# A change to a kernel

A Trainium2 kernel in Tile. Each change is traced through the code before it is run; then its result is given, and at the end why.

## The inputs

From the reference program:

~~~python
D_MODEL = 1024
BATCH = 1
SEQ = 512
DEPTH = 1
DEC_BATCH = 8
DEC_SEQ = 1
PAST_LEN = 4096
PAGE_SIZE = 128
D_POOL = D_MODEL // 2
POOL_WINDOWS = (2, 4, 8, 16)
POOL_GROUPS = len(POOL_WINDOWS)
POOL_GW = D_POOL // POOL_GROUPS
POOL_STATE = max(POOL_WINDOWS) - 1
D_RNN = D_MODEL
RNN_HEADS = 8
RNN_HD = D_RNN // RNN_HEADS
CONV_WIDTH = 4
LRU_C = 8.0
D_CHUNK = D_MODEL // 2
CHUNK = 128
CHUNK_GROUPS = 4
CHUNK_GW = D_CHUNK // CHUNK_GROUPS
N_BRANCH = 3
D_FF = 3 * D_MODEL
FFN_CONV = 3
EPS = 1e-6
IN_COLS = D_POOL + 2 * D_RNN + 2 * D_CHUNK + N_BRANCH * D_MODEL
IN_SPLITS = (D_POOL, D_POOL + D_RNN, D_POOL + 2 * D_RNN, D_POOL + 2 * D_RNN + 2 * D_CHUNK)
kernel_name = 'hybrid_pool_rglru_chunkmlp_decode_step'
_first_inputs = setup_inputs
_narrow_inputs = setup_inputs
~~~

The reference program's inputs, by name, type and shape:

~~~text
x_prompt: float32 [1, 512, 1024]
x_sample: float32 [8, 1, 1024]
state_pool: float32 [1, 8, 15, 512]
state_rnn_conv: float32 [1, 8, 3, 1024]
state_rnn_h: float32 [1, 8, 1024]
state_ffn_conv: float32 [1, 8, 2, 3072]
norm1_g: float32 [1, 1024]
w_in: float32 [1, 1024, 6656]
pool_w: float32 [1, 4, 128, 128]
pool_scale: float32 [1, 512]
rnn_conv_w: float32 [1, 4, 1024]
rnn_conv_b: float32 [1, 1024]
lru_wa: float32 [1, 8, 128, 128]
lru_ba: float32 [1, 1024]
lru_wx: float32 [1, 8, 128, 128]
lru_bx: float32 [1, 1024]
lru_lambda: float32 [1, 1024]
chunk_vnorm_g: float32 [1, 512]
chunk_ws: float32 [1, 4, 128, 128]
chunk_bs: float32 [1, 4, 128]
w_pa: float32 [1, 512, 1024]
w_pb: float32 [1, 1024, 1024]
w_pc: float32 [1, 512, 1024]
w_o: float32 [1, 1024, 1024]
norm2_g: float32 [1, 1024]
ffn_wg: float32 [1, 1024, 3072]
ffn_wu: float32 [1, 1024, 3072]
ffn_conv_w: float32 [1, 3, 3072]
ffn_conv_b: float32 [1, 3072]
ffn_wd: float32 [1, 3072, 1024]
final_norm_g: float32 [1024]
~~~

## The kernel

This version passes the check below. Lines that stand in the diff are not repeated here, as marked.

~~~python
# ... lines 1 to 4 stand in the diff
import concourse.tile as tile
from concourse import mybir
from concourse._compat import with_exitstack
F32 = mybir.dt.float32
F32R = mybir.dt.float32r
AF = mybir.ActivationFunctionType
ALU = mybir.AluOpType
PSUM = bass.MemoryType.PSUM
P = 128
D = 1024
SEQ = 512
NS = 8
T = SEQ + NS
TH = T // 2
KD = D // P
DP = 512
DC = 512
FF = 3 * D
# ... lines 23 to 29 stand in the diff
_PARAMS = [
    ("g1", 8), ("rcw", 32), ("rcb", 8), ("ba", 8), ("bx", 8), ("lam", 8), ("psc", 4), ("gv", 4),
    ("g2", 8), ("fcw", 72), ("fcb", 24), ("gf", 8), ("ws0", 4), ("bs0", 4),
]
PCOL, _o = {}, 0
for _n, _c in _PARAMS:
    PCOL[_n] = (_o, _c)
    _o += _c
NPAR = _o
S_H, S_RC, S_FF, S_PL = 0, 64, 64 + 192, 64 + 192 + 384
NSTATE = S_PL + 480
@with_exitstack
def trunk_kernel(ctx: ExitStack, tc: tile.TileContext, t: dict, o: dict):
    nc = tc.nc
    v, s, g, te = nc.vector, nc.scalar, nc.gpsimd, nc.tensor
    const = ctx.enter_context(tc.tile_pool(name="const", bufs=1))
    wp = ctx.enter_context(tc.tile_pool(name="wp", bufs=2))
    ap_ = ctx.enter_context(tc.tile_pool(name="act", bufs=1))
    pp = ctx.enter_context(tc.tile_pool(name="pp", bufs=4, space=PSUM))
    ctx.enter_context(tc.manual_schedule())
    def A(name, dt=F32, w=T):
        return ap_.tile([P, 536], dt, name=name, tag="a", bufs=NA)[:, :w]
    def PS(name):
        return pp.tile([P, 2, 512], F32, name=name, tag="ps")
    def acc(ps):
        return ps[:, :, :TH]
    def two(x):
# ... lines 57 to 227 stand in the diff
        v.scalar_tensor_tensor(l, x, sc_, f(h), op0=ALU.mult, op1=ALU.subtract)
        return h, l
    def square_add(a, x, name):
        q = A(name)
        s.activation(q, x, AF.Square)
        if a is None:
# ... lines 234 to 281 stand in the diff
        def conv():
            y = A(f"bc{j}")
            d["bc"] = y
            s.activation(y[:, :SEQ], ext[:, 0:SEQ], AF.Identity, scale=pc("rcw", j), bias=pc("rcb", j))
            for r in range(1, 4):
                v.scalar_tensor_tensor(y[:, :SEQ], ext[:, r:r + SEQ], pc("rcw", 8 * r + j), y[:, :SEQ],
# ... lines 288 to 318 stand in the diff
            h = A(f"h{j}")
            hs[j] = h
            v.tensor_tensor_scan(h[:, :SEQ], a[:, :SEQ], b[:, :SEQ], 0.0, op0=ALU.mult, op1=ALU.add)
# ... lines 322 to 426 stand in the diff
    def vtrans(c):
        ps = PS("vt")
        for k in range(4):
            te.transpose(ps[:, 0, k * P:(k + 1) * P], vt[k][:, c * P:(c + 1) * P], ident)
        vtok[c] = A(f"vtok{c}", w=512)
        s.activation(vtok[c], ps[:, 0, :], AF.Copy)
    def vmix(k):
        ps = PS("vm")
        for c in range(4):
            te.matmul(ps[:, 0, c * P:(c + 1) * P], vtok[c][:, k * P:(k + 1) * P], wsT[:, k, :], start=True, stop=True)
        m = A(f"mix{k}")
# ... lines 438 to 554 stand in the diff
}
def _layout(w):
    w = {k: np.asarray(a) for k, a in w.items()}
    con = np.ascontiguousarray
    def feat(a):
        return np.moveaxis(a.reshape(*a.shape[:-1], -1, P), -1, 0)
    def cols(a, nk, cw):
        n = a.shape[1] // cw
# ... lines 563 to 579 stand in the diff
    spread = lambda a: np.broadcast_to(a[None], (P, 4))
    r["par"] = con(np.concatenate([
        feat(w["norm1_g"][0]), feat(w["rnn_conv_w"][0]).reshape(P, 32), feat(w["rnn_conv_b"][0]),
        feat(w["lru_ba"][0]), feat(w["lru_bx"][0]), feat(w["lru_lambda"][0]), feat(w["pool_scale"][0]),
        feat(w["chunk_vnorm_g"][0]), feat(w["norm2_g"][0]), feat(w["ffn_conv_w"][0]).reshape(P, 72),
        feat(w["ffn_conv_b"][0]), feat(w["final_norm_g"]), spread(w["chunk_ws"][0][:, 0, 0]),
        spread(w["chunk_bs"][0][:, 0]),
    ], 1))
    sp, sr, sh, sf = (w[n][0] for n in ("state_pool", "state_rnn_conv", "state_rnn_h", "state_ffn_conv"))
    r["sts"] = con(np.concatenate([
        feat(sh).transpose(0, 2, 1).reshape(P, 64), feat(sr).transpose(0, 3, 2, 1).reshape(P, 192),
        feat(sf).transpose(0, 3, 2, 1).reshape(P, 384), feat(sp).transpose(0, 3, 1, 2).reshape(P, 480),
    ], 1))
    r["state_pool"], r["state_rnn_conv"], r["state_ffn_conv"] = con(sp), con(sr), con(sf)
    return r
def _results(r):
    y = r["y"].transpose(2, 1, 0).reshape(T, D)
    out, so = {}, 0
    for n, a, b in (("pool", 4, 23), ("rc", 8, 11), ("h", 8, 9), ("ff", 24, 10), ("cv", 4, 8)):
        q = r["small"][:, so:so + a * b].reshape(P, a, b)
        out[n] = q.transpose(2, 1, 0).reshape(b, a * P)
        so += a * b
    def state(n, rows, old):
        q = out[n]
        new = np.concatenate([r[old], q[rows:, None, :]], 1) if old else q[rows:]
        return q[None, None, :rows], new[None]
    pool = state("pool", 15, "pool_old")
    rconv = state("rc", 3, "rconv_old")
    ffn = state("ff", 2, "ffn_old")
    con = np.ascontiguousarray
    return tuple(con(a) for a in (
        y[None, :SEQ], y[SEQ:, None], *pool, *rconv, out["h"][None, :1], out["h"][None, 1:], *ffn,
        out["cv"][None, :, None, :],
    ))
def kernel(**inputs):
    import concourse.bacc as _bacc
    import concourse.tile as _tile
    from concourse.bass_utils import run_bass_kernel_spmd as _run
    nc = _bacc.Bacc("TRN2", target_bir_lowering=False, num_devices=1)
    arrays = {f"in_{n}": a for n, a in _layout(inputs).items()}
    t = {n[3:]: nc.dram_tensor(n, a.shape, F32, kind="ExternalInput").ap() for n, a in arrays.items()}
    o = {n: nc.dram_tensor(f"out_{n}", shape, F32, kind="ExternalOutput").ap() for n, shape in _OUTS.items()}
    with _tile.TileContext(nc) as tc:
        trunk_kernel(tc, t, o)
    r = _run(nc, [arrays], core_ids=[0])
    return _results({n: r.results[0][f"out_{n}"] for n in _OUTS})
~~~

## The check

Each version is built for the chip and then run in the instruction-level simulator with its race detector on. The run must end, and the outputs must be finite and agree with the reference within bounds. A version can fail by a data race, a semaphore race, a deadlock, NaN or inf, wrong values, a read of memory that it has not written, or a refusal by the build. The simulator fills memory that was never written with NaN and refuses most reads of bytes that still belong to an earlier tile. Tile gives a tile its slot at its first write; tiles of one tag take their slots in the order in which the code first writes them, while other ready work may be reordered; a deadlock over slots is found when the kernel is built.

## Change 1, to the kernel above

~~~diff
--- before.py
+++ after.py
@@ -1,4 +1,3 @@
-from collections import deque
 from contextlib import ExitStack
 import numpy as np
 import concourse.bass as bass
@@ -23,7 +22,6 @@
 MF = FF // P
 HALF = MF // 2
 KW = 6
-CW = 256
 EPS = 1e-6
 WINDOWS = (2, 4, 8, 16)
 T_A, T_BX, T_BG, T_U, T_V, T_GA, T_GB, T_GC = 0, 4, 12, 20, 24, 28, 36, 44
@@ -57,171 +55,162 @@
         return x.rearrange("p (h c) -> p h c", h=2)
     def f(x):
         return x.bitcast(F32)
-    xT = []
-    for k in range(KD):
-        x = A(f"x{k}")
-        nc.sync.dma_start(x, t["x"][:, k, :])
-        xT.append(x)
+    xT = [A(f"x{k}") for k in range(KD)]
     par = const.tile([P, NPAR], F32, name="par")
     nc.scalar.dma_start(par, t["par"])
     sts = const.tile([P, NSTATE], F32, name="sts")
-    nc.gpsimd.dma_start(sts, t["sts"])
     wsT = const.tile([P, 4, P], F32, name="wsT")
-    nc.gpsimd.dma_start(wsT, t["wsT"])
     bsb = const.tile([P, 4, P], F32, name="bsb")
-    nc.gpsimd.dma_start(bsb.rearrange("p g i -> p (g i)"), t["bs"].partition_broadcast(P))
     def pc(n, i=0, m=1):
         c = PCOL[n][0] + i
         return par[:, c:c + m]
-    chunks = []
     class Chunk:
-        def __init__(self, src, nk, cols):
-            self.src, self.nk, self.cols, self.n = src, nk, cols, nk * cols
-            chunks.append(self)
-        def load(self):
-            self.raw = wp.tile([P, 2048], F32, name="raw", bufs=3)
-            nc.sync.dma_start(self.raw[:, :self.n], self.src)
-        def split(self, parts=1):
-            self.h = wp.tile([P, 2048], F32R, name="wh", bufs=3)
-            self.l = wp.tile([P, 2048], F32R, name="wl", bufs=3)
-            st = self.n // parts
-            for i in range(parts):
-                q = slice(i * st, (i + 1) * st)
-                s.activation(self.h[:, q], self.raw[:, q], AF.Copy)
-                v.tensor_sub(self.l[:, q], self.raw[:, q], f(self.h[:, q]))
-        def w(self, k, c):
-            a = k * self.cols + c * P
-            return self.h[:, a:a + P], self.l[:, a:a + P]
-    def mm(ps, w, x, first, last):
+        def __init__(self, src, nk, nt=1, tag="", size=1024):
+            self.src, self.nk, self.nt, self.tag, self.size = src, nk, nt, tag, size
+            self.n = nk * nt * P
+        def load(self, parts=(0, None)):
+            if not hasattr(self, "raw"):
+                self.raw = wp.tile([P, self.size], F32, name="raw" + self.tag, bufs=2 if self.tag else RAW)
+            q = slice(parts[0] * P, parts[1] * P if parts[1] else self.n)
+            nc.sync.dma_start(self.raw[:, q], self.src[:, q])
+        def high(self, parts=(0, None)):
+            if not hasattr(self, "h"):
+                self.h = wp.tile([P, self.size], F32R, name="wh" + self.tag, bufs=2 if self.tag else HS)
+            q = slice(parts[0] * P, parts[1] * P if parts[1] else self.n)
+            s.activation(self.h[:, q], self.raw[:, q], AF.Copy)
+        def low(self, parts=(0, None)):
+            if not hasattr(self, "l"):
+                self.l = wp.tile([P, self.size], F32R, name="wl" + self.tag, bufs=2 if self.tag else LS)
+            q = slice(parts[0] * P, parts[1] * P if parts[1] else self.n)
+            v.tensor_sub(self.l[:, q], self.raw[:, q], f(self.h[:, q]))
+        def w(self, k, a=0):
+            c = (k * self.nt + a) * P
+            return self.h[:, c:c + P], self.l[:, c:c + P]
+    def mm(ps, w, x, first, last, halves=(0, 1)):
         ops = ((w[0], x[0]), (w[0], x[1]), (w[1], x[0]))
         for n, (ww, xx) in enumerate(ops):
-            for h in range(2):
+            for h in halves:
                 te.matmul(ps[:, h, :TH], ww, xx[:, h * TH:(h + 1) * TH],
                           start=first and n == 0, stop=last and n == 2)
-    bg = deque()
-    def run_bg(n):
-        for _ in range(n):
-            if bg:
-                bg.popleft()()
-    nxt = [0, 0]
-    def prefetch(i):
-        while nxt[0] <= min(i + 3, len(chunks) - 1):
-            chunks[nxt[0]].load()
-            nxt[0] += 1
-        while nxt[1] <= min(i + 1, len(chunks) - 1):
-            chunks[nxt[1]].split(4 if nxt[1] == 0 else 1)
-            nxt[1] += 1
-    def proj(c, X, post, nbg=3, late=0):
-        i = chunks.index(c)
-        prefetch(i)
-        nt, nk = c.cols // P, c.nk
-        if late:
-            pss = [PS("pj") for _ in range(nt)]
-            for a in range(nt):
-                for k in range(nk - late):
-                    mm(pss[a], c.w(k, a), X[k], k == 0, False)
-            for a in range(nt):
-                for k in range(nk - late, nk):
-                    mm(pss[a], c.w(k, a), X[k], False, k == nk - 1)
-                post(a, pss[a])
-                run_bg(nbg)
-        else:
-            for a in range(nt):
-                ps = PS("pj")
-                for k in range(nk):
-                    mm(ps, c.w(k, a), X[k], k == 0, k == nk - 1)
-                post(a, ps)
-                run_bg(nbg)
-    c_lru = Chunk(t["lru"], 16, P)
-    c_bx = [Chunk(t["w_in"][(T_BX + 2 * i) // 2], KD, CW) for i in range(4)]
-    chunks.remove(c_lru)
-    chunks.insert(2, c_lru)
-    c_a = [Chunk(t["w_in"][(T_A + 2 * i) // 2], KD, CW) for i in range(2)]
-    c_pw = Chunk(t["pool_w"], 4, P)
-    c_ga, c_pa, c_v, c_u, c_gc, c_pc = [], [], [], [], [], []
-    for i in range(4):
-        c_ga.append(Chunk(t["w_in"][(T_GA + 2 * i) // 2], KD, CW))
-        c_pa.append(Chunk(t["w_pa"][i], 4, CW))
-    for i in range(2):
-        c_v.append(Chunk(t["w_in"][(T_V + 2 * i) // 2], KD, CW))
-    for i in range(2):
-        c_u.append(Chunk(t["w_in"][(T_U + 2 * i) // 2], KD, CW))
-    for i in range(4):
-        c_gc.append(Chunk(t["w_in"][(T_GC + 2 * i) // 2], KD, CW))
-        c_pc.append(Chunk(t["w_pc"][i], 4, CW))
-    c_bg = [Chunk(t["w_in"][(T_BG + 2 * i) // 2], KD, CW) for i in range(4)]
-    c_gb = [Chunk(t["w_in"][(T_GB + 2 * i) // 2], KD, CW) for i in range(4)]
-    c_pb = [Chunk(t["w_pb"][i], KD, CW) for i in range(4)]
-    c_wo = [Chunk(t["w_o"][i], KD, CW) for i in range(4)]
-    c_ff = []
-    for p in range(2):
-        gu, dn = [], []
-        for i in range(HALF // 2):
-            gu.append((Chunk(t["wg"][p * HALF // 2 + i], KD, CW), Chunk(t["wu"][p * HALF // 2 + i], KD, CW)))
-        for i in range(4):
-            dn.append([Chunk(t["wd"][p, i, q], KW, CW) for q in range(2)])
-        c_ff.append((gu, dn))
-    chunks[0].load()
-    chunks[1].load()
-    nxt[0] = 2
+    now = [0.0]
+    later = []
+    def after(n, fn):
+        later.append((now[0] + n, len(later) + done[0], fn))
+    done = [0]
+    def run_later(until):
+        while later and min(later)[0] <= until:
+            e = min(later)
+            later.remove(e)
+            done[0] += 1
+            e[2]()
+    def chain(n, fns):
+        for i, fn in enumerate(fns):
+            if fn:
+                after(n + i, fn)
+    jobs, order = [], []
+    def job(parts, post, pre=None, halves=(0, 1)):
+        jobs.append((parts, post, pre, halves))
+        for c, _, _ in parts:
+            if c not in order:
+                order.append(c)
+    def run_jobs():
+        ahead = [(LOADS, "raw", Chunk.load), (HLEAD, "h", Chunk.high), (LLEAD, "l", Chunk.low)]
+        at = [0] * 3
+        for parts, post, pre, halves in jobs:
+            if pre:
+                pre()
+            i = max(order.index(c) for c, _, _ in parts)
+            for n, (lead, what, fn) in enumerate(ahead):
+                while at[n] <= min(i + lead, len(order) - 1):
+                    if not hasattr(order[at[n]], what):
+                        fn(order[at[n]])
+                    at[n] += 1
+            ps = PS("pj")
+            n, tot = 0, sum(c.nk for c, _, _ in parts)
+            for c, a, X in parts:
+                for k in range(c.nk):
+                    mm(ps, c.w(k, a), X(k), n == 0, n == tot - 1, halves)
+                    n += 1
+            now[0] += tot / 8 * len(halves) / 2
+            post(ps)
+            run_later(now[0] + 1e-6)
+        run_later(1e9)
+    def win(i):
+        return Chunk(t["w_in"][i], KD)
+    c_lru = [Chunk(t["lru"][i], 4, 1, "q", 512) for i in range(4)]
+    c_pw = Chunk(t["pool_w"], 4, 1, "q", 512)
     ones = const.tile([P, 1], F32, name="ones")
     g.memset(ones, 1.0)
     ident = const.tile([P, P], F32, name="ident")
     g.memset(ident, 1.0)
     g.affine_select(out=ident, in_=ident, compare_op=ALU.is_equal, fill=0.0, base=0,
                     pattern=[[-1, P]], channel_multiplier=1)
-    g.affine_select(out=wsT, in_=wsT, compare_op=ALU.is_ge, fill=0.0, base=0,
-                    pattern=[[0, 4], [1, P]], channel_multiplier=-1)
-    rc = const.tile([P, 16], F32, name="rc")
-    g.iota(rc, pattern=[[1, 16]], base=1, channel_multiplier=0, allow_small_or_imprecise_dtypes=True)
-    v.reciprocal(rc, rc)
+    onesr = const.tile([P, P], F32R, name="onesr")
+    v.tensor_copy(onesr, ones.to_broadcast([P, P]))
     small = const.tile([P, 4 * 23 + 8 * 11 + 8 * 9 + 24 * 10 + 4 * 8], F32, name="small")
     so, views = 0, {}
     for n, a, b in (("pool", 4, 23), ("rc", 8, 11), ("h", 8, 9), ("ff", 24, 10), ("cv", 4, 8)):
         views[n] = small[:, so:so + a * b].rearrange("p (a b) -> p a b", b=b)
         so += a * b
+    rc = const.tile([P, 16], F32, name="rc")
     hb = const.tile([P, 16], F32, name="hb")
-    v.tensor_scalar_mul(hb, par[:, PCOL["ba"][0]:PCOL["ba"][0] + 16], 0.5)
     sp2 = const.tile([P, 8], F32, name="sp2")
-    lam = pc("lam", 0, 8)
     sc = [const.tile([P, 8], F32, name=f"sc{i}") for i in range(4)]
-    v.tensor_scalar_mul(sc[0], lam, -1.0)
-    v.tensor_tensor(sc[1], sc[0], lam, op=ALU.max)
-    s.activation(sc[2], sc[1], AF.Exp, scale=-1.0)
-    v.tensor_scalar_add(sc[1], sc[2], 2.0)
-    v.reciprocal(sc[3], sc[1])
-    v.tensor_mul(sc[1], sc[2], sc[3])
-    v.tensor_mul(sc[2], sc[1], sc[1])
-    v.tensor_scalar(sc[3], sc[2], 1.0 / 17, 1.0 / 15, op0=ALU.mult, op1=ALU.add)
-    for n in (13, 11, 9, 7, 5, 3, 1):
-        v.tensor_mul(sc[3], sc[3], sc[2])
-        v.tensor_scalar_add(sc[3], sc[3], 1.0 / n)
-    v.tensor_mul(sc[3], sc[3], sc[1])
-    v.tensor_scalar(sc[0], sc[0], 0.0, 2.0, op0=ALU.max, op1=ALU.mult)
-    v.scalar_tensor_tensor(sp2, sc[3], 4.0, sc[0], op0=ALU.mult, op1=ALU.add)
+    rst = const.tile([P, 8, NS], F32, name="rst")
+    fst = const.tile([P, MF, NS], F32, name="fst")
+    cx = const.tile([P, MF, NS], F32, name="cx")
     rcs = sts[:, S_RC:S_FF].rearrange("p (j r b) -> p j r b", j=8, r=3)
     ffs = sts[:, S_FF:S_PL].rearrange("p (m r b) -> p m r b", m=MF, r=2)
     pls = sts[:, S_PL:].rearrange("p (g b r) -> p g b r", g=4, b=NS)
     h0s = sts[:, S_H:S_RC].rearrange("p (j b) -> p j b", b=NS)
-    def state_conv(name, n, taps, st, w, b):
-        r = const.tile([P, n, NS], F32, name=name)
-        x = const.tile([P, n, NS], F32, name=name + "x")
+    def state_conv(r, n, taps, st, w, b):
         bc = lambda q: q.unsqueeze(2).to_broadcast([P, n, NS])
         for i in range(taps):
-            d = r if i == 0 else x
+            d = r if i == 0 else cx[:, :n]
             g.tensor_tensor(d, st[:, :, i, :], bc(pc(w, i * n, n)), op=ALU.mult)
-            g.tensor_tensor(r, r, x if i else bc(pc(b, 0, n)), op=ALU.add)
-        return r
-    rst = state_conv("rst", 8, 3, rcs, "rcw", "rcb")
-    fst = state_conv("fst", MF, 2, ffs, "fcw", "fcb")
-    nc.gpsimd.dma_start(o["pool_old"], t["state_pool"][:, 1:, :])
-    nc.gpsimd.dma_start(o["rconv_old"], t["state_rnn_conv"][:, 1:, :])
-    nc.gpsimd.dma_start(o["ffn_old"], t["state_ffn_conv"][:, 1:, :])
+            g.tensor_tensor(r, r, d if i else bc(pc(b, 0, n)), op=ALU.add)
+    def constants():
+        nc.gpsimd.dma_start(sts, t["sts"])
+        nc.gpsimd.dma_start(wsT, t["wsT"])
+        nc.gpsimd.dma_start(bsb.rearrange("p g i -> p (g i)"), t["bs"].partition_broadcast(P))
+        g.iota(rc, pattern=[[1, 16]], base=1, channel_multiplier=0, allow_small_or_imprecise_dtypes=True)
+        g.affine_select(out=wsT, in_=wsT, compare_op=ALU.is_ge, fill=0.0, base=0,
+                        pattern=[[0, 4], [1, P]], channel_multiplier=-1)
+        state_conv(rst, 8, 3, rcs, "rcw", "rcb")
+        state_conv(fst, MF, 2, ffs, "fcw", "fcb")
+        nc.gpsimd.dma_start(o["pool_old"], t["state_pool"][:, 1:, :])
+        nc.gpsimd.dma_start(o["rconv_old"], t["state_rnn_conv"][:, 1:, :])
+        nc.gpsimd.dma_start(o["ffn_old"], t["state_ffn_conv"][:, 1:, :])
+    def softplus():
+        lam = pc("lam", 0, 8)
+        v.reciprocal(rc, rc)
+        v.tensor_scalar_mul(hb, par[:, PCOL["ba"][0]:PCOL["ba"][0] + 16], 0.5)
+        v.tensor_scalar_mul(sc[0], lam, -1.0)
+        v.tensor_tensor(sc[1], sc[0], lam, op=ALU.max)
+        s.activation(sc[2], sc[1], AF.Exp, scale=-1.0)
+        v.tensor_scalar_add(sc[1], sc[2], 2.0)
+        v.reciprocal(sc[3], sc[1])
+        v.tensor_mul(sc[1], sc[2], sc[3])
+        v.tensor_mul(sc[2], sc[1], sc[1])
+        v.tensor_scalar(sc[3], sc[2], 1.0 / 17, 1.0 / 15, op0=ALU.mult, op1=ALU.add)
+        for n in (13, 11, 9, 7, 5, 3, 1):
+            v.tensor_mul(sc[3], sc[3], sc[2])
+            v.tensor_scalar_add(sc[3], sc[3], 1.0 / n)
+        v.tensor_mul(sc[3], sc[3], sc[1])
+        v.tensor_scalar(sc[0], sc[0], 0.0, 2.0, op0=ALU.max, op1=ALU.mult)
+        v.scalar_tensor_tensor(sp2, sc[3], 4.0, sc[0], op0=ALU.mult, op1=ALU.add)
     def hilo(x, name):
         h, l = A(name + "h", F32R), A(name + "l", F32R)
         s.activation(h, x, AF.Copy)
         v.tensor_sub(l, x, f(h))
         return h, l
+    def hilos(xs, names):
+        r = [(A(n + "h", F32R), A(n + "l", F32R)) for n in names]
+        for x, (h, _) in zip(xs, r):
+            s.activation(h, x, AF.Copy)
+        for x, (h, l) in zip(xs, r):
+            v.tensor_sub(l, x, f(h))
+        return r
     def hilo_scaled(x, sc_, name):
         h, l = A(name + "h", F32R), A(name + "l", F32R)
         s.activation(h, x, AF.Copy, scale=sc_)
@@ -234,48 +223,53 @@
             return q
         v.tensor_add(a, a, q)
         return a
-    def rstd_small(sums, d, name):
-        ps = PS(name + "p")
-        for q in range(5):
-            c0 = q * P if q < 4 else T - P
-            for n, sm in enumerate(sums):
-                te.matmul(ps[:, 0, q:q + 1], sm[:, c0:c0 + P], ones, start=n == 0, stop=n == len(sums) - 1)
-        w = [const.tile([P, 8], F32, name=f"{name}{i}")[:, :5] for i in range(4)]
-        v.tensor_scalar(w[0], ps[:, 0, :5], 1.0 / d, EPS, op0=ALU.mult, op1=ALU.add)
+    def rstd_small(sums, d, name, c0=0, n=5, m=T // 5):
+        ps = PS(name + "p")[:m, 0, :n]
+        for i, sm in enumerate(sums):
+            for q in range(n):
+                te.matmul(ps[:, q:q + 1], sm[:, c0 + q * m:c0 + q * m + m], ones,
+                          start=i == 0, stop=i == len(sums) - 1)
+        w = [const.tile([P, 8], F32, name=f"{name}{i}")[:m, :n] for i in range(4)]
+        v.tensor_scalar(w[0], ps, 1.0 / d, EPS, op0=ALU.mult, op1=ALU.add)
         s.activation(w[1], w[0], AF.Sqrt)
         v.reciprocal(w[2], w[1])
         v.tensor_mul(w[3], w[2], w[2])
         v.tensor_mul(w[3], w[3], w[0])
         v.tensor_scalar(w[3], w[3], -0.5, 1.5, op0=ALU.mult, op1=ALU.add)
         v.tensor_mul(w[2], w[2], w[3])
-        return w[2]
-    def rstd_bcast(sums, d, name):
-        r = rstd_small(sums, d, name)
+        rh = const.tile([P, 8], F32R, name=f"{name}h")[:m, :n]
+        v.tensor_copy(rh, w[2])
+        v.tensor_sub(w[3], w[2], f(rh))
+        r = []
+        for i, x in enumerate((f(rh), w[3])):
+            dg = A(f"{name}d{i}", F32R)[:m, :n * m]
+            v.tensor_tensor(dg.rearrange("p (n m) -> p n m", n=n), ident[:m, :m].unsqueeze(1).to_broadcast([m, n, m]),
+                            x.unsqueeze(2).to_broadcast([m, n, m]), op=ALU.mult)
+            r.append(dg)
+        return r, m, n * m
+    def rstd_psum(r, name):
+        r, m, tot = r
         ps = PS(name + "b")
-        for q in range(4):
-            te.matmul(ps[:, 0, q * P:(q + 1) * P], r[:, q:q + 1].to_broadcast([P, P]), ident, start=True, stop=True)
-        te.matmul(ps[:, 1, :NS], r[:, 4:5].to_broadcast([P, P]), ident[:, P - NS:], start=True, stop=True)
+        for i, dg in enumerate(r):
+            for h in range(tot // TH):
+                te.matmul(ps[:, h, :TH], onesr[:m, :], dg[:, h * TH:(h + 1) * TH], start=i == 0, stop=i == 1)
+        return ps
+    def rstd_bcast(r, name):
         out = A(name + "r")
-        s.activation(out[:, :SEQ], ps[:, 0, :], AF.Copy)
-        s.activation(out[:, SEQ:], ps[:, 1, :NS], AF.Copy)
+        s.activation(two(out), acc(rstd_psum(r, name)), AF.Copy)
         return out
-    xg = []
-    a1 = None
-    for k in range(KD):
-        xg.append(hilo_scaled(xT[k], pc("g1", k), f"xg{k}_"))
-        if k == 0:
-            prefetch(0)
-    xn = []
-    rs1 = []
-    def norm1_stats():
-        a = None
+    xg, xn, rs1 = [], [], []
+    first = [win(T_BX + j) for j in range(8)]
+    order += first[:2]
+    sq1 = [None]
+    def norm1_sums():
         for k in range(KD):
-            a = square_add(a, xT[k], f"xq{k}")
-        rs1.append(rstd_bcast([a], D, "n1"))
-    def norm1_apply(k):
-        y = A(f"xs{k}")
-        v.scalar_tensor_tensor(y, xT[k], pc("g1", k), rs1[0], op0=ALU.mult, op1=ALU.mult)
-        xn.append(hilo(y, f"xn{k}_"))
+            sq1[0] = square_add(sq1[0], xT[k], f"xq{k}")
+    def norm1_apply(ks):
+        ys = [A(f"xs{k}") for k in ks]
+        for y, k in zip(ys, ks):
+            v.scalar_tensor_tensor(y, xT[k], pc("g1", k), rs1[0], op0=ALU.mult, op1=ALU.mult)
+        xn.extend(hilos(ys, [f"xn{k}_" for k in ks]))
     hs = [None] * 8
     def lru(j, ext):
         d = {}
@@ -288,31 +282,44 @@
                                        op0=ALU.mult, op1=ALU.add)
             v.scalar_tensor_tensor(y[:, SEQ:], ext[:, 3 + SEQ:], pc("rcw", 24 + j), rst[:, j, :],
                                    op0=ALU.mult, op1=ALU.add)
+            if j % 2 == 0:
+                c_lru[j // 2].load()
         def split():
             d["x"] = hilo(d["bc"], f"bc{j}_")
+            if j % 2 == 0:
+                c_lru[j // 2].high()
+                c_lru[j // 2].low()
         def gates():
             for n, off in (("r", 0), ("i", 8)):
                 ps = PS("lru")
-                mm(ps, c_lru.w(off + j, 0), d["x"], True, True)
+                mm(ps, c_lru[j // 2].w(2 * (j % 2) + off // 8), d["x"], True, True)
                 y = A(f"{n}{j}")
                 s.activation(two(y), acc(ps), AF.Tanh, scale=0.5, bias=hb[:, off + j:off + j + 1])
                 d[n] = y
+            th = d["r"]
+            s.activation(th, th, AF.Tanh, scale=sp2[:, j:j + 1], bias=sp2[:, j:j + 1])
         def decay():
             th, u = d["r"], d["i"]
-            s.activation(th, th, AF.Tanh, scale=sp2[:, j:j + 1], bias=sp2[:, j:j + 1])
             v.scalar_tensor_tensor(u, u, 1.0, d["bc"], op0=ALU.add, op1=ALU.mult)
             q = A(f"q{j}")
             d["q"] = q
-            v.tensor_scalar_add(q, th, 1.0)
-        def recip():
-            v.reciprocal(d["q"], d["q"])
+            v.tensor_scalar(th, th, 0.0, None, op0=ALU.max)
+            s.activation(q, th, AF.Identity, bias=ones)
+        def recip0():
+            v.reciprocal(d["q"][:, :TH], d["q"][:, :TH])
+        def recip1():
+            v.reciprocal(d["q"][:, TH:], d["q"][:, TH:])
         def coef():
             q, u, th = d["q"], d["i"], d["r"]
             v.tensor_mul(u, u, q)
             v.tensor_mul(q, q, th)
             v.tensor_scalar(q, q, -2.0, 1.0, op0=ALU.mult, op1=ALU.add)
-        def root():
-            s.activation(d["r"], d["r"], AF.Sqrt)
+            roots.append((th, scan))
+            if j % 2:
+                for x, _ in roots:
+                    s.activation(x, x, AF.Sqrt)
+                chain(1, [fn for _, fn in roots])
+                roots.clear()
         def scan():
             a, b, sq = d["q"], d["i"], d["r"]
             v.tensor_mul(b, b, sq)
@@ -322,105 +329,125 @@
             v.tensor_mul(h[:, SEQ:], a[:, SEQ:], h0s[:, j, :])
             v.tensor_add(h[:, SEQ:], h[:, SEQ:], b[:, SEQ:])
             v.tensor_copy(views["h"][:, j, :], h[:, SEQ - 1:])
-        return conv, split, gates, decay, recip, coef, root, scan
-    for i, c in enumerate(c_bx):
-        def post(a, ps, i=i):
-            j = 2 * i + a
-            if j == 0:
-                norm1_stats()
+        return conv, split, None, gates, decay, recip0, recip1, coef
+    roots = []
+    held = {}
+    def bx_raw(j, ps):
+        ext = A(f"bx{j}", w=3 + T)
+        g.memset(ext[:, :3], 0.0)
+        s.activation(two(ext[:, 3:]), acc(ps), AF.Copy)
+        held[j] = ext
+    def bx_post(j, ps=None):
+        if ps is None:
+            ext = held.pop(j)
+            v.tensor_mul(ext[:, 3:], ext[:, 3:], rs1[0])
+        else:
             ext = A(f"bx{j}", w=3 + T)
             g.memset(ext[:, :3], 0.0)
             v.tensor_mul(two(ext[:, 3:]), acc(ps), two(rs1[0]))
-            v.tensor_copy(views["rc"][:, j, :], ext[:, SEQ:])
-            bg.extend(lru(j, ext))
-            norm1_apply(j)
-        proj(c, xg, post, nbg=0)
-    pieces = [[bg.popleft() for _ in range(8)] for _ in range(8)]
-    conv, split, gates, decay, recip, coef, root, scan = range(8)
-    order = []
-    for b in range(4):
-        js = range(2 * b, 2 * b + 2)
-        for j in js:
-            order += [(j, conv), (j, split), (j, gates), (j, decay), (j, recip), (j, coef)]
-        order.append([(j, root) for j in js])
-        order += [(j, scan) for j in js]
-    for e in order:
-        es = e if isinstance(e, list) else [e]
-        bg.append(lambda es=es: [pieces[j][n]() for j, n in es])
+        v.tensor_copy(views["rc"][:, j, :], ext[:, SEQ:])
+        chain(max(0, int(LRU0 + LRUS * j) - now[0]), lru(j, ext))
+    def bx_job(j):
+        def post(ps):
+            if j < 4:
+                bx_raw(j, ps)
+            if j == 0:
+                norm1_sums()
+            elif j == 1:
+                pass
+            elif j == 2:
+                rs1.append(rstd_small([sq1[0]], D, "n1"))
+            elif j == 3:
+                rs1[0] = rstd_bcast(rs1[0], "n1")
+                norm1_apply((0, 1))
+            else:
+                bx_post(j, ps)
+                if j < 7:
+                    norm1_apply((2 * j - 6, 2 * j - 5))
+                after(1, lambda: bx_post(j - 4))
+        job([(first[j], 0, lambda k: xg[k])], post)
+    for j in range(8):
+        bx_job(j)
     ya = [None] * 4
+    pd = [None] * 4
     merged = [None] * 8
-    def pool_tile(gi, ps):
+    def pool_post(gi, ps):
         w = WINDOWS[gi]
         n = 15 + SEQ
         a = A(f"a{gi}", w=15 + T)
         g.memset(a[:, :15], 0.0)
         s.activation(two(a[:, 15:]), acc(ps), AF.Copy)
-        v.tensor_copy(views["pool"][:, gi, :], a[:, SEQ:])
         d = A(f"pd{gi}")
         st = d[:, SEQ:]
-        v.tensor_reduce(st, pls[:, gi, :, 16 - w:], axis=mybir.AxisListType.X, op=ALU.add)
-        cur, width, k = a, n, 1
-        while k < w:
-            y = A(f"ps{gi}_{k}", w=n)
-            v.tensor_add(y[:, k:n], cur[:, k:n], cur[:, :n - k]) if k == 1 else \
-                v.tensor_add(y[:, 2 * k - 1:n], cur[:, 2 * k - 1:n], cur[:, k - 1:n - k])
-            cur, k = y, 2 * k
-        v.tensor_add(st, st, a[:, 15 + SEQ:])
-        v.scalar_tensor_tensor(st, st, 1.0 / w, a[:, 15 + SEQ:], op0=ALU.mult, op1=ALU.subtract)
-        v.scalar_tensor_tensor(d[:, :SEQ], cur[:, 15:n], 1.0 / w, a[:, 15:n], op0=ALU.mult, op1=ALU.subtract)
-        v.tensor_mul(d[:, :w - 1], cur[:, 15:14 + w], rc[:, :w - 1])
-        v.tensor_sub(d[:, :w - 1], d[:, :w - 1], a[:, 15:14 + w])
-        return hilo(d, f"pd{gi}_")
-    pd = {}
-    for i, c in enumerate(c_a):
-        def post(a, ps, i=i):
-            pd[2 * i + a] = pool_tile(2 * i + a, ps)
-        proj(c, xn, post)
-    def pool_out(gi):
-        ps = PS("po")
-        mm(ps, c_pw.w(gi, 0), pd[gi], True, True)
-        h, l = A(f"ya{gi}h", F32R), A(f"ya{gi}l", F32R)
-        s.activation(two(h), acc(ps), AF.Copy, scale=pc("psc", gi))
-        v.scalar_tensor_tensor(two(l), acc(ps), pc("psc", gi), two(f(h)), op0=ALU.mult, op1=ALU.subtract)
-        ya[gi] = (h, l)
-    def gate_proj(c, gt):
-        def post(a, ps):
-            y = A("gt")
-            s.activation(two(y), acc(ps), AF.Tanh, scale=0.5)
-            gt.append(y)
-        proj(c, xn, post)
-    def merge(c, X, gt, i, first):
-        def post(a, ps):
-            y = gt[a]
-            v.scalar_tensor_tensor(two(y), two(y), 1.0, acc(ps), op0=ALU.add, op1=ALU.mult)
-            j = 2 * i + a
-            if first:
-                merged[j] = y
-            else:
-                v.tensor_add(merged[j], merged[j], y)
-        proj(c, X, post, nbg=2)
-    for i in range(4):
-        gt = []
-        gate_proj(c_ga[i], gt)
-        if i == 0:
-            prefetch(chunks.index(c_pw))
-            for gi in range(4):
-                pool_out(gi)
-        merge(c_pa[i], ya, gt, i, True)
+        def sums():
+            v.tensor_copy(views["pool"][:, gi, :], a[:, SEQ:])
+            v.tensor_reduce(st, pls[:, gi, :, 16 - w:], axis=mybir.AxisListType.X, op=ALU.add)
+            cur, k = a, 1
+            while k < w:
+                y = A(f"ps{gi}_{k}", w=n)
+                lo = 2 * k - 1
+                v.tensor_add(y[:, lo:n], cur[:, lo:n], cur[:, lo - k:n - k])
+                cur, k = y, 2 * k
+            v.tensor_add(st, st, a[:, 15 + SEQ:])
+            v.scalar_tensor_tensor(st, st, 1.0 / w, a[:, 15 + SEQ:], op0=ALU.mult, op1=ALU.subtract)
+            v.scalar_tensor_tensor(d[:, :SEQ], cur[:, 15:n], 1.0 / w, a[:, 15:n], op0=ALU.mult, op1=ALU.subtract)
+            v.tensor_mul(d[:, :w - 1], cur[:, 15:14 + w], rc[:, :w - 1])
+            v.tensor_sub(d[:, :w - 1], d[:, :w - 1], a[:, 15:14 + w])
+        def split():
+            pd[gi] = hilo(d, f"pd{gi}_")
+        def out():
+            ps = PS("po")
+            mm(ps, c_pw.w(gi), pd[gi], True, True)
+            h, l = A(f"ya{gi}h", F32R), A(f"ya{gi}l", F32R)
+            s.activation(two(h), acc(ps), AF.Copy, scale=pc("psc", gi))
+            v.scalar_tensor_tensor(two(l), acc(ps), pc("psc", gi), two(f(h)), op0=ALU.mult, op1=ALU.subtract)
+            ya[gi] = (h, l)
+        chain(1, [sums, split, None, out])
+    def pool_w():
+        c_pw.load()
+        c_pw.high()
+        c_pw.low()
+    for gi in range(4):
+        job([(win(T_A + gi), 0, lambda k: xn[k])], lambda ps, gi=gi: pool_post(gi, ps), pool_w if gi == 0 else None)
+    def gate_jobs(i0, js, gt):
+        for j in js:
+            def post(ps, j=j):
+                y = A("gt")
+                s.activation(two(y), acc(ps), AF.Tanh, scale=0.5)
+                gt[j] = y
+            job([(win(i0 + j), 0, lambda k: xn[k])], post)
+    def merge_jobs(c, i, X, gt, first):
+        for a in range(2):
+            def post(ps, j=2 * i + a):
+                y = gt.pop(j)
+                v.scalar_tensor_tensor(two(y), two(y), 1.0, acc(ps), op0=ALU.add, op1=ALU.mult)
+                if first:
+                    merged[j] = y
+                else:
+                    v.tensor_add(merged[j], merged[j], y)
+            job([(c, a, lambda k: X[k])], post)
+    def branch(i0, src, X, lead, first):
+        gt = {}
+        cs = [Chunk(src[i], 4, 2) for i in range(4)]
+        gate_jobs(i0, range(lead), gt)
+        for i in range(4):
+            gate_jobs(i0, range(lead + 2 * i, min(8, lead + 2 * i + 2)), gt)
+            merge_jobs(cs[i], i, X, gt, first)
+    branch(T_GA, t["w_pa"], ya, GLEAD, True)
     vt = [None] * 4
     vst = [None]
-    for i, c in enumerate(c_v):
-        def post(a, ps, i=i):
-            k = 2 * i + a
-            vt[k] = A(f"v{k}")
-            s.activation(two(vt[k]), acc(ps), AF.Gelu_apprx_tanh)
-            vst[0] = square_add(vst[0], vt[k], f"vq{k}")
-        proj(c, xn, post)
     vtok = [None] * 4
     yc = [None] * 4
     mix = {}
-    def vnorm():
-        r = rstd_bcast([vst[0]], DC, "nv")
+    us = {}
+    def v_post(k, ps):
+        vt[k] = A(f"v{k}")
+        s.activation(two(vt[k]), acc(ps), AF.Gelu_apprx_tanh)
+        vst[0] = square_add(vst[0], vt[k], f"vq{k}")
+    def vnorm_a():
+        vst[0] = rstd_small([vst[0]], DC, "nv")
+    def vnorm_b():
+        r = rstd_bcast(vst[0], "nv")
         for k in range(4):
             v.scalar_tensor_tensor(vt[k], vt[k], pc("gv", k), r, op0=ALU.mult, op1=ALU.mult)
             v.tensor_copy(views["cv"][:, k, :], vt[k][:, SEQ:])
@@ -438,117 +465,149 @@
         v.tensor_tensor(m[:, :SEQ].rearrange("p (c i) -> p c i", c=4), ps[:, 0, :].rearrange("p (c i) -> p c i", c=4),
                         bsb[:, k:k + 1, :].to_broadcast([P, 4, P]), op=ALU.add)
         v.tensor_scalar(m[:, SEQ:], vt[k][:, SEQ:], pc("ws0", k), pc("bs0", k), op0=ALU.mult, op1=ALU.add)
-        mix[k] = m
-    us = {}
-    for i, c in enumerate(c_u):
-        def post(a, ps, i=i):
-            k = 2 * i + a
-            u = A(f"u{k}")
-            s.activation(two(u), acc(ps), AF.Gelu_apprx_tanh)
-            us[k] = u
-            if k == 0:
-                vnorm()
-            if k == 1:
-                for q in range(4):
-                    vtrans(q)
-            if k == 2:
-                for q in range(4):
-                    vmix(q)
-            if k >= 2:
-                for q in ((0, 1, 2) if k == 2 else (3,)):
-                    v.tensor_mul(us[q], us[q], mix[q])
-                    yc[q] = hilo(us[q], f"yc{q}_")
-        proj(c, xn, post)
-    for i in range(4):
-        gt = []
-        gate_proj(c_gc[i], gt)
-        merge(c_pc[i], yc, gt, i, False)
-    run_bg(len(bg))
+        v.tensor_mul(us[k], us[k], m)
+    def u_post(k, ps):
+        us[k] = A(f"u{k}")
+        s.activation(two(us[k]), acc(ps), AF.Gelu_apprx_tanh)
+    def yc_split(k):
+        yc[k] = hilo(us[k], f"yc{k}_")
+    def v_last(ps):
+        v_post(3, ps)
+        chain(1, [
+            vnorm_a, vnorm_b, None, lambda: (vtrans(0), vtrans(1)), lambda: (vtrans(2), vtrans(3)),
+            lambda: (vmix(0), vmix(1)), lambda: (vmix(2), vmix(3), yc_split(0), yc_split(1)),
+            lambda: (yc_split(2), yc_split(3)),
+        ])
+    for k in range(4):
+        job([(win(T_V + k), 0, lambda k: xn[k])], v_last if k == 3 else lambda ps, k=k: v_post(k, ps))
+    for k in range(4):
+        job([(win(T_U + k), 0, lambda k: xn[k])], lambda ps, k=k: u_post(k, ps))
+    branch(T_GC, t["w_pc"], yc, CLEAD, False)
     yb = [None] * 8
-    for i, c in enumerate(c_bg):
-        def post(a, ps, i=i):
-            j = 2 * i + a
-            y = A(f"bg{j}")
-            s.activation(two(y), acc(ps), AF.Gelu_apprx_tanh)
-            v.tensor_mul(y, y, hs[j])
-            yb[j] = hilo(y, f"yb{j}_")
-        proj(c, xn, post)
-    gts = []
-    for i in range(4):
-        gate_proj(c_gb[i], gts)
     mg = [None] * 8
-    for i in range(4):
-        def post(a, ps, i=i):
-            j = 2 * i + a
-            y = gts[j]
-            v.scalar_tensor_tensor(two(y), two(y), 1.0, acc(ps), op0=ALU.add, op1=ALU.mult)
-            v.tensor_add(y, y, merged[j])
-            mg[j] = hilo_scaled(y, 0.5, f"mg{j}_")
-        proj(c_pb[i], yb, post)
+    gb = {}
+    def bg_post(j, ps):
+        y = A(f"bg{j}")
+        s.activation(two(y), acc(ps), AF.Gelu_apprx_tanh)
+        v.tensor_mul(y, y, hs[j])
+        yb[j] = hilo(y, f"yb{j}_")
+    def pb_post(j, ps):
+        y = gb[j]
+        v.scalar_tensor_tensor(two(y), two(y), 1.0, acc(ps), op0=ALU.add, op1=ALU.mult)
+        v.tensor_add(y, y, merged[j])
+        mg[j] = hilo_scaled(y, 0.5, f"mg{j}_")
+    for j in range(8):
+        job([(win(T_BG + j), 0, lambda k: xn[k])], lambda ps, j=j: bg_post(j, ps))
+    gate_jobs(T_GB, range(8), gb)
+    for j in range(8):
+        job([(Chunk(t["w_pb"][j], KD), 0, lambda k: yb[k])], lambda ps, j=j: pb_post(j, ps))
     xg2 = [None] * 8
     x1 = xT
     st2 = [None]
-    for i in range(4):
-        def post(a, ps, i=i):
-            j = 2 * i + a
+    def wo_post(j, ps):
+        v.tensor_add(two(x1[j]), acc(ps), two(x1[j]))
+        xg2[j] = hilo_scaled(x1[j], pc("g2", j), f"x1{j}_")
+        st2[0] = square_add(st2[0], x1[j], f"x1q{j}")
+    for j in range(8):
+        job([(Chunk(t["w_o"][j], KD), 0, lambda k: mg[k])], lambda ps, j=j: wo_post(j, ps))
+    rs2 = [None]
+    st3 = [None, None]
+    root = const.tile([P, 1], F32, name="root")
+    fy = {}
+    def fg_post(m, ps):
+        ext = A(f"fg{m}", w=2 + T)
+        g.memset(ext[:, :2], 0.0)
+        if rs2[0] is None:
+            s.activation(two(ext[:, 2:]), acc(ps), AF.Copy)
+            return ext
+        v.tensor_mul(two(ext[:, 2:]), acc(ps), two(rs2[0]))
+        fg_rest(m, ext)
+    def fg_rest(m, ext):
+        v.tensor_copy(views["ff"][:, m, :], ext[:, SEQ:])
+        y = A(f"fc{m}")
+        s.activation(y[:, :SEQ], ext[:, :SEQ], AF.Identity, scale=pc("fcw", m), bias=pc("fcb", m))
+        for r in range(1, 3):
+            v.scalar_tensor_tensor(y[:, :SEQ], ext[:, r:r + SEQ], pc("fcw", r * MF + m), y[:, :SEQ],
+                                   op0=ALU.mult, op1=ALU.add)
+        v.scalar_tensor_tensor(y[:, SEQ:], ext[:, 2 + SEQ:], pc("fcw", 2 * MF + m), fst[:, m, :],
+                               op0=ALU.mult, op1=ALU.add)
+        s.activation(y, y, AF.Gelu_apprx_tanh)
+        v.tensor_mul(y, y, rs2[0])
+        fy[m] = y
+    def g_post(m, ps):
+        ext = fg_post(m, ps)
+        if m == 0:
+            held[0] = ext
+            n2[0] = rstd_small([st2[0]], D, "n2")
+        elif m == 1:
+            rs2[0] = rstd_bcast(n2[0], "n2")
+            for i, x in enumerate((held.pop(0), ext)):
+                v.tensor_mul(x[:, 2:], x[:, 2:], rs2[0])
+                fg_rest(i, x)
+    n2 = [None]
+    hh = [None] * MF
+    def u2_post(m, ps):
+        y = fy.pop(m)
+        v.tensor_mul(two(y), acc(ps), two(y))
+        hh[m] = hilo(y, f"h{m}_")
+    def dn_post(p, j, ps, halves):
+        if len(halves) == 2:
             v.tensor_add(two(x1[j]), acc(ps), two(x1[j]))
-            xg2[j] = hilo_scaled(x1[j], pc("g2", j), f"x1{j}_")
-            st2[0] = square_add(st2[0], x1[j], f"x1q{j}")
-        proj(c_wo[i], mg, post, late=1 if i == 0 else 0)
-    rs2 = [None]
-    st3 = [None]
-    for p, (gu, dn) in enumerate(c_ff):
-        hh = [None] * HALF
-        for i, (cg, cu) in enumerate(gu):
-            gr = []
-            def post_g(a, ps, i=i):
-                m = p * HALF + 2 * i + a
-                if rs2[0] is None:
-                    rs2[0] = rstd_bcast([st2[0]], D, "n2")
-                ext = A(f"fg{m}", w=2 + T)
-                g.memset(ext[:, :2], 0.0)
-                v.tensor_mul(two(ext[:, 2:]), acc(ps), two(rs2[0]))
-                v.tensor_copy(views["ff"][:, m, :], ext[:, SEQ:])
-                y = A(f"fc{m}")
-                s.activation(y[:, :SEQ], ext[:, :SEQ], AF.Identity, scale=pc("fcw", m), bias=pc("fcb", m))
-                for r in range(1, 3):
-                    v.scalar_tensor_tensor(y[:, :SEQ], ext[:, r:r + SEQ], pc("fcw", r * MF + m), y[:, :SEQ],
-                                           op0=ALU.mult, op1=ALU.add)
-                v.scalar_tensor_tensor(y[:, SEQ:], ext[:, 2 + SEQ:], pc("fcw", 2 * MF + m), fst[:, m, :],
-                                       op0=ALU.mult, op1=ALU.add)
-                s.activation(y, y, AF.Gelu_apprx_tanh)
-                v.tensor_mul(y, y, rs2[0])
-                gr.append(y)
-            def post_u(a, ps, i=i):
-                y = gr[a]
-                v.tensor_mul(two(y), acc(ps), two(y))
-                hh[2 * i + a] = hilo(y, f"h{2 * i + a}_")
-            proj(cg, xg2, post_g, late=1 if p == 0 and i == 0 else 0)
-            proj(cu, xg2, post_u)
-        for i, (ca, cb) in enumerate(dn):
-            prefetch(chunks.index(ca))
-            pss = [PS("dn") for _ in range(2)]
-            for a in range(2):
-                for k in range(KW):
-                    mm(pss[a], ca.w(k, a), hh[k], k == 0, False)
-            prefetch(chunks.index(cb))
-            for a in range(2):
-                j = 2 * i + a
-                for k in range(KW):
-                    mm(pss[a], cb.w(k, a), hh[KW + k], False, k == KW - 1)
-                v.tensor_add(two(x1[j]), acc(pss[a]), two(x1[j]))
-                if p == 1:
-                    if j < 7:
-                        st3[0] = square_add(st3[0], x1[j], f"x2q{j}")
-                    else:
-                        last = square_add(None, x1[j], f"x2q{j}")
-                    s.activation(x1[j], x1[j], AF.Copy, scale=pc("gf", j))
-    nc.scalar.dma_start(o["small"], small)
-    r3 = rstd_bcast([st3[0], last], D, "n3")
-    for j in range(8):
-        v.tensor_mul(x1[j], x1[j], r3)
-        (nc.sync if j % 2 == 0 else nc.scalar).dma_start(o["y"][:, j, :], x1[j])
-NA = 56
+            if p == 1:
+                if j == 0:
+                    nc.scalar.dma_start(o["small"], small)
+                    s.activation(root, ones, AF.Sqrt)
+                st3[0] = square_add(st3[0], x1[j], f"x2q{j}")
+            return
+        h = halves[0]
+        c = slice(h * TH, h * TH + TH)
+        v.tensor_add(x1[j][:, c], ps[:, h, :TH], x1[j][:, c])
+        q = A(f"x2q{j}{h}")
+        s.activation(q[:, c], x1[j][:, c], AF.Square)
+        if j < 7:
+            v.tensor_add(st3[0][:, c], st3[0][:, c], q[:, c])
+        else:
+            if h == 0:
+                after(TAIL[0], lambda: st3.__setitem__(1, rstd_small([st3[0], q], D, "n30", 0, 4, TH // 4)))
+                after(TAIL[1], lambda: last(0))
+            else:
+                st3[1] = rstd_small([st3[0], q], D, "n31", TH, 4, TH // 4)
+                last(1)
+    def last(h):
+        ps = rstd_psum(st3[1], f"n3{h}")
+        c = slice(h * TH, h * TH + TH)
+        for j in range(8):
+            v.scalar_tensor_tensor(x1[j][:, c], x1[j][:, c], pc("gf", j), ps[:, 0, :TH], op0=ALU.mult, op1=ALU.mult)
+            (nc.sync if j % 2 == 0 else nc.scalar).dma_start(o["y"][:, j, c], x1[j][:, c])
+    for p in range(2):
+        for i in range(HALF // 2):
+            for m in (p * HALF + 2 * i, p * HALF + 2 * i + 1):
+                job([(Chunk(t["wg"][m], KD), 0, lambda k: xg2[k])], lambda ps, m=m: g_post(m, ps))
+            for m in (p * HALF + 2 * i, p * HALF + 2 * i + 1):
+                job([(Chunk(t["wu"][m], KD), 0, lambda k: xg2[k])], lambda ps, m=m: u2_post(m, ps))
+        cs = [[(Chunk(t["wd"][p, j, q], KW), 0, lambda k, o=p * HALF + q * KW: hh[o + k]) for q in range(2)]
+              for j in range(8)]
+        n = 8 if p == 0 else 6
+        for js, halves in ((range(n), (0, 1)), (range(n, 8), (0,)), (range(n, 8), (1,))):
+            for j in js:
+                job(cs[j], lambda ps, p=p, j=j, halves=halves: dn_post(p, j, ps, halves), None, halves)
+    c0 = order[0]
+    for k in range(KD):
+        if k % 2 == 0:
+            c0.load((k, k + 2))
+        nc.sync.dma_start(xT[k], t["x"][:, k, :])
+    order[1].load()
+    for k in range(KD):
+        if k % 2 == 0:
+            c0.high((k, k + 2))
+            c0.low((k, k + 2))
+        xg.append(hilo_scaled(xT[k], pc("g1", k), f"xg{k}_"))
+    after(1, constants)
+    after(4, softplus)
+    run_jobs()
+NA, RAW, HS, LS, LOADS, HLEAD, LLEAD = 58, 5, 5, 4, 4, 3, 2
+LRU0, LRUS, GLEAD, CLEAD = 8, 3, 4, 4
+TAIL = (0.5, 1.0)
 _SMALL = 4 * 23 + 8 * 11 + 8 * 9 + 24 * 10 + 4 * 8
 _OUTS = {
     "y": (P, KD, T), "small": (P, _SMALL), "pool_old": (NS, 14, DP), "rconv_old": (NS, 2, D), "ffn_old": (NS, 1, FF),
@@ -563,17 +622,17 @@
         return con(a.reshape(nk, P, n, cw).transpose(2, 1, 0, 3).reshape(n, P, nk * cw))
     x = np.concatenate([w["x_prompt"][0], w["x_sample"][:, 0]], 0)
     r = {"x": con(x.T.reshape(KD, P, T).transpose(1, 0, 2))}
-    r["w_in"] = cols(w["w_in"][0], KD, CW)
-    r["w_pa"] = cols(w["w_pa"][0], 4, CW)
-    r["w_pb"] = cols(w["w_pb"][0], KD, CW)
-    r["w_pc"] = cols(w["w_pc"][0], 4, CW)
-    r["w_o"] = cols(w["w_o"][0], KD, CW)
-    r["wg"] = cols(w["ffn_wg"][0], KD, CW)
-    r["wu"] = cols(w["ffn_wu"][0], KD, CW)
-    wd = w["ffn_wd"][0].reshape(2, 2, KW, P, 4, CW)
-    r["wd"] = con(wd.transpose(0, 4, 1, 3, 2, 5).reshape(2, 4, 2, P, KW * CW))
+    r["w_in"] = cols(w["w_in"][0], KD, P)
+    r["w_pa"] = cols(w["w_pa"][0], 4, 2 * P)
+    r["w_pb"] = cols(w["w_pb"][0], KD, P)
+    r["w_pc"] = cols(w["w_pc"][0], 4, 2 * P)
+    r["w_o"] = cols(w["w_o"][0], KD, P)
+    r["wg"] = cols(w["ffn_wg"][0], KD, P)
+    r["wu"] = cols(w["ffn_wu"][0], KD, P)
+    wd = w["ffn_wd"][0].reshape(2, 2, KW, P, 4, 2 * P)
+    r["wd"] = con(wd.transpose(0, 4, 1, 3, 2, 5).reshape(2, 8, 2, P, KW * P))
     lru = np.stack([w["lru_wa"][0], w["lru_wx"][0]])
-    r["lru"] = con(lru.transpose(2, 0, 1, 3).reshape(P, 2048))
+    r["lru"] = con(lru.reshape(2, 4, 2, P, P).transpose(1, 3, 2, 0, 4).reshape(4, P, 512))
     r["pool_w"] = con(w["pool_w"][0].transpose(1, 0, 2).reshape(P, 512))
     r["wsT"] = con(w["chunk_ws"][0].transpose(2, 0, 1))
     r["bs"] = con(w["chunk_bs"][0].reshape(512))
~~~

### Trace

1. The hunks, in order.
- Imports and `CW`: both dropped.
- Head: `Chunk` gets 128-column pieces with tags raw/wh/wl (5/5/4 slots of 4096 B) and rawq/whq/wlq (2 slots of 2048 B). `mm` gains `halves`. An event list (`after`, `chain`, `run_later`) and a job list (`run_jobs`) replace `bg` and `proj`.
- Constants move into `constants()` and `softplus()`; `onesr` and `cx` are new.
- `rstd_small` loops sums outside and columns inside, and builds diagonals `dg`. `rstd_psum` is new.
- RNN: the chain per head is scheduled by time, and `c_lru` has four pieces.
- Pool, gates, merges, chunk branch: jobs plus timed chains. FFN: the last two output tiles run in halves, with `TAIL`.
- `NA` goes from 56 to 58.
- `_layout`: `cols(..., P)`, new `wd` and `lru` layouts.

2. Space, per partition.
- act: 58·2144 = 124352.
- wp: 20480 + 20480 + 16384 + 12288 = 69632.
- const: par 800, sts 4480, wsT 2048, bsb 2048, ident 512, onesr 512, small 2096, rc/hb/sp2/sc 288, rst 256, fst 768, cx 768, five rstd sets 800, ones and root 64 padded. The sum is 15440.
- The total is 209424. The Trainium skill's SBUF page gives about 208 KiB usable. It fits by about 3,400 B.

3. Weight slots. Before job i, `run_jobs` loads up to i+4, makes high up to i+3 and low up to i+2. raw(i+4) takes the slot of i−1, whose low was made at job i−3. wh(i+3) takes that of i−2, and wl(i+2) that of i−2; both are consumed by then. At the tail, tiles 6 and 7 hold four chunks, against five wh and four wl slots. Closed. For tag "q", the loads come in the order lru0 (t=8), pw (before job 9), lru1 (t=14, entered after `gates(1)` at 14), lru2 (t=20, after pw's last `out` at 16), lru3 (t=26). Closed.

4. Does `lru` index properly? `transpose(1, 3, 2, 0, 4)` gives columns (head in pair, gate), matching `w(2 * (j % 2) + off // 8)`. `rs1[0]` is set at j=3, before `bx_post`. `sp2` and `hb` come at t=4, before the first gate at 11. Closed.

5. The clock. A job with 8 k-tiles adds 1; a merge with 4 adds 0.5. bx ends at 8, pool at 12, GA at 24 (8 gates, 8 merges), V at 28, U at 32. GC gates 0 and 1 end at 33 and 34. Head j starts at s = 8+3j: conv s, split s+1, gates s+3, decay s+4, coef s+7. Scans of a pair follow the odd head's coef by 1 and 2.

6. Live tiles of tag "a", first places. At t=23: xT 8, xn 16, ya 8, merged/gate 8, and the RNN: hs 2, heads 2 and 3 with 3 each, head 4 with 5 in passing, heads 5 to 7 about 3. That is 56. At t=20 the upper bound is 57. Both fit in 58. At the end of the `gb` gates: xT 8, xn 16, merged 8, yb 16, gb 8 = 56. Closed.

7. t=34. `v_last` runs at now=28, so `chain(1, ...)` puts `vnorm_a` at 29, `vnorm_b` at 30, `vtrans` at 32 and 33, `vmix(0), vmix(1)` at 34. `run_later(34)` follows the post of GC gate 1. Tiles written, with later readers:
- xT 8 (residual), xn 16 (GC, BG, GB): 24.
- merged 8: 32.
- vt 4 (`vmix` reads `vt[k][:, SEQ:]` after m's first write): 36.
- us 4: 40.
- vtok 4: 44.
- hs 0 to 5 (scans 4 and 5 at 31 and 32): 50.
- Head 6 (s=26): coef at 33, scan at 37, so r, i, q: 53.
- Head 7 (s=29): decay at 33, so r, i, q: 56.
- GC gates `gt[0]`, `gt[1]`: 58.
Then `m = A(f"mix{k}")` for k=0 is the 59th tile, and `NA` is 58.

8. Can a slot come free by work running ahead? Tiles of the tag are first written in code order, so nothing past mix0 may take a slot. vtok would come free after all four `vmix` matmul groups, which write only PSUM. PSUM has four "ps" slots, taken in the order vm0, vm1, pj of gate 2, vm2, vm3. vm0 and vm1 wait for their m. Gate 2's pj is read only by the activation into a new `y = A("gt")`, queued behind mix0 and mix1. vm2 takes the fourth slot, and vm3 has none. vtok therefore stays held.

9. Other holders: the scan of heads 6 and 7 first writes `h`, a later tile. Merges need `yc`, which is split from us after mix. BG and GB come later still. vt[0] waits for m itself. No release is reachable, so the wait closes on itself.

10. Values, if the build got through: `wd.transpose(0, 4, 1, 3, 2, 5)` has dims (2, 4, 2, P, KW, 256), reshaped to (2, 8, 2, P, 768). Element [0,0,0][1,0] has flat offset 768, which is row 0, k=3, column 0 of the old block: W[384, 0]. The matmul wants W[1, 0]. The down-projection is scrambled.

11. `rstd_small([st3[0], q], ...)` with the sum loop outside: columns 0 to 3 all start, then the second sum adds. The Trainium skill's PSUM page says a start clears the bits of the whole bank in the written quadrants, so columns 0 to 2 are overwritten by the second sum. On a chip, wrong scale.

12. TAIL: after tile 7 half 0 at N, `last(0)` is due at N+1. Next jobs end at N+0.75 and N+1.5. The post of the latter sets `st3[1]` to n31 before `last(0)` reads it. Half 0 gets the other half's scale.

13. Ranking: steps 10 and 12 are wrong values on every schedule, met only when the run ends. Steps 7 to 9 come at the build: 59 live tiles against 58 slots, one over, with no release ahead. The forecast is a deadlock over slots, with wrong values behind it should the count be one too high.

Verdict before the run: it deadlocks (chance of passing: 3 in 100).

### Result

The version deadlocked.

~~~text
DeadlockException: Deadlock detected!
Tile raw_3078 (needed by I-3079, InstDMACopy from kernel.py::75) is waiting for a slot of tag 'raw' (without tag= or offset=, a tile's tag is its name) of pool 'wp' (bufs=5); all of that tag's slots are held by raw_2707, raw_2785, raw_2861, raw_2945, raw_3015.
Tile mix0_2848 (needed by I-2849, InstTensorTensor from kernel.py::465) is waiting for a slot of tag 'a' of pool 'act' (bufs=58); all of that tag's slots are held by gt_1178, gt_1266, gt_1366, gt_1449, gt_1518, gt_1601, gt_1736, gt_1827, gt_2762, gt_2840, h0_1676, h1_1767, h2_2119, h3_2213, h4_2605, h5_2702, i6_2428, i7_2684, q6_2524, q7_2768, r6_2419, r7_2675, u0_2409, u1_2516, u2_2601, u3_2665, v0_2113, v1_2179, v2_2273, v3_2348, vtok0_2692, vtok1_2699, vtok2_2776, vtok3_2783, x0_69, x1_70, x2_71, x3_72, x4_73, x5_74, x6_75, x7_76, xn0_h_476, xn0_l_477, xn1_h_478, xn1_l_479, xn2_h_574, xn2_l [cut]
Tile vm_2928 (needed by I-2929, InstMatmult from kernel.py::463) is waiting for a slot of tag 'ps' of pool 'pp' (bufs=4); all of that tag's slots are held by pj_2867, vm_2843, vm_2852, vm_2919.
If the tiles on a line above must be live at the same time, raise bufs= for their tag or give some of them another tag.
  line 681, in kernel: with _tile.TileContext(nc) as tc:
~~~

## Trying a fix

Step 7 found it: mix0_2848 waits while 58 tiles of tag 'a' hold every slot; the printed list is cut. Mixing inside vt[k], already transposed and copied to cv, needs no new tile or bytes. Steps 10, 11 and 12 stand, so their lines are mended too.

~~~diff
--- before.py
+++ after.py
@@ -226,6 +226,6 @@
     def rstd_small(sums, d, name, c0=0, n=5, m=T // 5):
         ps = PS(name + "p")[:m, 0, :n]
-        for i, sm in enumerate(sums):
-            for q in range(n):
+        for q in range(n):
+            for i, sm in enumerate(sums):
                 te.matmul(ps[:, q:q + 1], sm[:, c0 + q * m:c0 + q * m + m], ones,
                           start=i == 0, stop=i == len(sums) - 1)
@@ -462,5 +462,5 @@
         for c in range(4):
             te.matmul(ps[:, 0, c * P:(c + 1) * P], vtok[c][:, k * P:(k + 1) * P], wsT[:, k, :], start=True, stop=True)
-        m = A(f"mix{k}")
+        m = vt[k]
         v.tensor_tensor(m[:, :SEQ].rearrange("p (c i) -> p c i", c=4), ps[:, 0, :].rearrange("p (c i) -> p c i", c=4),
                         bsb[:, k:k + 1, :].to_broadcast([P, 4, P]), op=ALU.add)
@@ -608,5 +608,5 @@
 NA, RAW, HS, LS, LOADS, HLEAD, LLEAD = 58, 5, 5, 4, 4, 3, 2
 LRU0, LRUS, GLEAD, CLEAD = 8, 3, 4, 4
-TAIL = (0.5, 1.0)
+TAIL = (0.5, 0.75)
 _SMALL = 4 * 23 + 8 * 11 + 8 * 9 + 24 * 10 + 4 * 8
 _OUTS = {
@@ -630,5 +630,5 @@
     r["wg"] = cols(w["ffn_wg"][0], KD, P)
     r["wu"] = cols(w["ffn_wu"][0], KD, P)
-    wd = w["ffn_wd"][0].reshape(2, 2, KW, P, 4, 2 * P)
+    wd = w["ffn_wd"][0].reshape(2, 2, KW, P, 8, P)
     r["wd"] = con(wd.transpose(0, 4, 1, 3, 2, 5).reshape(2, 8, 2, P, KW * P))
     lru = np.stack([w["lru_wa"][0], w["lru_wx"][0]])
~~~

At 34 the count stays 58. At 37 it reaches 58 again: x 8, xn 16, merged 8, h 7, heads six tiles, five gates, yc 8. It never passes NA. Each column now finishes both sums before the next start, the eight wd tiles match their chunks, and last(0) precedes n31. The remaining risk is a hidden fault or a miscount at that second peak, which has no slack. Chance of passing: 82 in 100.

The patched version passed the check.

The pass shows that reusing `vt[k]` cures the slot deadlock with `NA` still 58; it was not run on a chip. The three value edits are right by the code. The forecast's count at 37 is one too high: `v.tensor_mul(b, b, sq)` is the last use of head 6's `r` and stands before the first write of its `h`, so 57 tiles are live there, and one slot is spare. The reuse adds no wait on another engine, since `vmix` already needs all four `vtok`. Given up are the separate mix tile and the job, the second half of tile 7, that stood between `rstd_small` of the first half and `last(0)`. One more slot in `NA` is another place to mend, not run.

## Why change 1 failed

A tile gets its slot at its first write, and tiles of a tag are first written in code order; the check states both. Before the change, `vmix` ran in the posts of U, before any GC gate took a slot.

The values follow other rules. A reshape after a transpose keeps element order, so the 128-column split must come first. A start clears the written bits of its whole bank in the quadrants that it writes, by the Trainium skill's PSUM page. A scheduled lambda reads `st3[1]` when it runs.

On a chip. The build stops while the instructions are being ordered, so no program exists and nothing reaches a chip.

The trace in hindsight. Step 7 decided it, with step 8 closing the way out; both hold. Step 2 pads `ones` and `root` but not `small` (2096 B is not a multiple of 32), so its total is 16 B short, which changes nothing. Step 1 is loose: the pieces of `w_pa` and `w_pc` stay `2 * P` columns wide. Step 6 rests partly on an estimate ("about 3"); the build got past its places at t=20 and t=23 without stalling, and in the failing version never reached the `gb` gates. Step 9 overlooks one release: the scan of head 6 begins with `v.tensor_mul(b, b, sq)`, which writes in place and is the last use of `r`, so it needs no later tile. It comes after mix0 in the code, and the message still lists r6_2419 as held, so the build did not get to it.

The faults in steps 10 to 12 were never run alone. The code and the PSUM page bear them out, and the patched version, which passed, has none of them.

To carry over. When work is moved onto a timed event list, count the live tiles of each shared tag at the event where chains from different branches meet. Then check whether the last use of any holder can be reached while the new tile still waits.
